# A change to a kernel

A Trainium2 kernel in Tile. Each change is traced through the code before it is run; then its result is given, and at the end why.

## The inputs

From the reference program:

~~~python
D_MODEL = 1024
BATCH = 1
SEQ = 256
DEPTH = 1
HEAD_DIM = 64
N_HEADS_FOX = 8
N_HEADS_MOBA = 8
FOX_WIDTH = N_HEADS_FOX * HEAD_DIM
MOBA_WIDTH = N_HEADS_MOBA * HEAD_DIM
MIX_WIDTH = FOX_WIDTH + MOBA_WIDTH
IN_WIDTH = 3 * FOX_WIDTH + 3 * MOBA_WIDTH + N_HEADS_FOX
Q_BLOCK = 128
MOBA_BLOCK = 256
MOBA_TOPK = 3
MOBA_Q_CHUNK = 64
NUM_BUCKETS = 32
MAX_DISTANCE = 128
N_EXPERTS = 32
TOP_K = 4
D_EXPERT = D_MODEL
SWIGLU_LIMIT = 7.0
SWIGLU_ALPHA = 1.702
EXPERT_ROW_BLOCK = 128
RMS_EPS = 1e-6
D_FF = 2816
F_GROUPS = 4
F_GROUP_CH = 128
F_WIDTH = F_GROUPS * F_GROUP_CH
DA_HEADS = 4
DA_HEAD_DIM = 64
DA_V_DIM = 2 * DA_HEAD_DIM
QK_WIDTH = DA_HEADS * 2 * DA_HEAD_DIM
V_WIDTH = DA_HEADS * DA_V_DIM
GATE_WIDTH = 2 * D_MODEL
IN_WIDTH_2 = F_WIDTH + 2 * QK_WIDTH + V_WIDTH + GATE_WIDTH
REL_BUCKETS = 32
REL_MAX_DIST = 128
NORM_EPS = 1e-6
SUBLN_EPS = 1e-5
_drawn_inputs = setup_inputs
def setup_inputs(seed=0):
    out = dict(first_inputs(seed))
    for name, value in second_inputs(seed + 1).items():
        if name != "x":
            out[name + "_2"] = value
    return out
def setup_inputs(seed=0):
    import zlib
    import numpy as np
    out = dict(_drawn_inputs(seed))
    spreads = {}
    factors = {'g_post_ffn': 3.39,
     'b_router': 2.841,
     'b_gate_up': 8.0,
     'b_down': 8.0,
     'ffn1_norm_2': 6.884,
     'mix_norm_2': 4.402,
     'lambda_q2_2': 37.52,
     'lambda_k2_2': 200.0,
     'subln_g_2': 179.325,
     'ffn2_norm_2': 29.562,
     'final_norm_2': 22.516,
     'rel_bias_2': 7.101,
     'lambda_k1_2': 4.118}
    for name, (base, spread) in spreads.items():
        noise = np.random.default_rng([zlib.crc32(name.encode()), seed]).standard_normal(out[name].shape)
        drawn = base * np.exp(spread * noise) if base else spread * noise
        out[name] = jnp.asarray(drawn.astype(out[name].dtype))
    for name, factor in factors.items():
        out[name] = (out[name] * factor).astype(out[name].dtype)
    return out
~~~

## The kernel

This version passes the check below. Parts that the changes do not touch are left out, as marked.

~~~python
import numpy as np
from contextlib import ExitStack
import concourse.bass as bass
import concourse.tile as tile
from concourse import mybir
import concourse._compat as _compat
def _quiet(msg, *args, **kwargs):
    pass
_compat.warn_once_per_call_stack = _quiet
_compat.log.warn_once_per_call_stack = _quiet
try:
    bass.log.warn_once_per_call_stack = _quiet
# ... lines 13 to 16 left out
BF = mybir.dt.bfloat16
# ... lines 18 to 22 left out
PSUM = bass.MemoryType.PSUM
AX = mybir.AxisListType
T, D, KD = 256, 1024, 8
NE, SL = 32, 64
# ... lines 27 to 39 left out
def _consts():
    p = np.arange(128)
    ident = np.eye(128)
# ... lines 43 to 50 left out
    c1 = np.concatenate([ident, ones, iota, sel3, sel4], axis=1).astype(np.float32)
# ... lines 52 to 78 left out
def build(tc, A, out, dbg=None):
# ... lines 80 to 83 left out
    keep = ctx.enter_context(tc.tile_pool(name="keep", bufs=1))
# ... lines 85 to 101 left out
    ident, ones, iota, sel3 = c1[:, 0:128], c1[:, 128:256], c1[:, 256:384], c1[:, 384:416]
    sel4 = c1[:, 416:424]
    def V(name, j=None):
        a, b = _V[name]
        return vecs[:, a:b] if j is None else vecs[:, a + j:a + j + 1]
# ... lines 107 to 109 left out
    for n, js in (("ada", (0,)), ("win", (0,)), ("ada", (1,)), ("win", (1,)), ("ada", (2, 3)), ("small", ()),
                  ("win", (2, 5)), ("bexp", ()), ("ada", (4,)), ("win", (3,)), ("ada", (5, 6)), ("win", (4,)),
                  ("ada", (7,)), ("wout", (0,)), ("ada", (8, 9)), ("wout", (1,)), ("ada", (10, 11))):
        for j in js:
# ... lines 114 to 118 left out
    for e in range(NE):
        for j in range(4):
            add(("gu", e, j), A["w_gate_up"][e, 256 * j:256 * j + 256, :].rearrange("(k p) f -> p k f", p=128))
        for j in range(2):
            add(("dn", e, j), A["w_down"][e, 512 * j:512 * j + 512, :].rearrange("(k p) f -> p k f", p=128))
    def plan_ffn(n):
        for c in range(11):
            add((n, "gu", c), A[n + "_gu"][c])
            if c % 2 == 0:
                k0 = 2 * c
                nk = min(4, NFF - k0)
                add((n, "dn", c // 2), A[n + "_wd"][128 * k0:128 * (k0 + nk), :].rearrange("(k p) f -> p k f", p=128),
# ... lines 131 to 142 left out
    tiles = {}
# ... lines 144 to 146 left out
    second_e = index["dn", 1, 0]
    def fill():
        while state["issued"] < len(plan):
            i = state["issued"]
            key, src, cols, parts = plan[i]
            if src is None:
# ... lines 153 to 155 left out
            free = [(state["done"].get(c, 0) if c is not None else -1, r, n)
                    for r, rg in enumerate(rings[:1 if i >= first2 else 2 if i >= last_e else 4 if i >= second_e else 5])
                    for n, c in enumerate(rg["slots"]) if c is None or c in state["done"]]
# ... lines 159 to 176 left out
    def chunk(key):
        return tiles[index[key]]
# ... lines 179 to 183 left out
    def split(pool, src, shape, tag, bufs, pattern=None):
        hi = pool.tile(shape, F32R, name=tag + "h", bufs=bufs)
        lo = pool.tile(shape, F32R, name=tag + "l", bufs=bufs)
        nc.scalar.activation(hi, src, AF.Copy)
        nc.vector.tensor_tensor(lo, src, hi.bitcast(F32), op=OP.subtract)
        return hi, lo
    class Stream:
# ... lines 191 to 193 left out
        def _make(self, n, eng=None):
            while self.made < min(n, len(self.pieces)):
# ... lines 196 to 198 left out
                src = view(chunk(key) if key else None)
# ... lines 200 to 206 left out
                nc.scalar.activation(dh, src, AF.Copy)
# ... lines 208 to 216 left out
        def ahead(self, n=None, eng=None):
            self._make(self.used + (self.bufs - 1 if n is None else n), eng)
# ... lines 219 to 247 left out
    pa = fa.enter_context(tc.tile_pool(name="pa", bufs=1, side="right"))
    fs = ExitStack()
    ps = fs.enter_context(tc.tile_pool(name="psa", bufs=2, space=PSUM))
# ... lines 251 to 257 left out
    rest, tri = early[:, 0:1536], early[:, 1536:2048]
    strict = pa.tile([128, 128], F32, name="strict")
    oh = pa.tile([32, 384], F32, name="st", bufs=2)
# ... lines 261 to 277 left out
    for q in range(4):
        for key, cuts in ((("ada", q), (0, 2048, 3072, 4096)), (("win", 0), (1024 * q, 1024 * q + 1024)),
                          (("win", 1), (1024 * q, 1024 * q + 1024))):
            for a, b in zip(cuts, cuts[1:]):
                nc.sync.dma_start(chunk(key)[:, a:b], A[key[0]][key[1]][:, a:b])
# ... lines 283 to 292 left out
    def csb_half(c):
        p = ps.tile([128, 512], F32, name="mm")
        for i in range(4):
            nc.tensor.matmul(p[:, 128 * i:128 * i + 128], lhsT=sg[:, 4 * c + i:4 * c + i + 1].to_broadcast([128, 128]),
                             rhs=ident, start=True, stop=True, skip_group_check=True)
# ... lines 298 to 301 left out
    def ada_cols(j, i, col):
        w = chunk(("ada", j))[:, 2048 + 1024 * i:3072 + 1024 * i]
# ... lines 304 to 308 left out
    def ada_rows(j, r, tag="sc"):
        w = chunk(("ada", j))
# ... lines 311 to 316 left out
        if r == 0:
            ada_row[0] = pa.tile([128, 256], F32, name="row", bufs=1)
            nc.scalar.activation(ada_row[0], p, AF.Copy)
        else:
            nc.vector.tensor_add(ada_row[0], ada_row[0], p)
    def ada_sum(n, dst, b, row=None, tag="sc", bufs=2):
        row = ada_row.pop(0) if row is None else row
# ... lines 324 to 371 left out
    def high(k):
        ht[k] = pa.tile([128, T], F32, name="sq", bufs=3)
        nc.scalar.activation(ht[k], xr[:, k], AF.Identity, bias=mod[:, k:k + 1], scale=gm[:, k:k + 1])
        nc.scalar.activation(hh[:, k], ht[k], AF.Copy)
# ... lines 376 to 399 left out
    def moba_table():
# ... lines 401 to 404 left out
        tb = pa.tile([8, 384], F32, name="st", bufs=2)
        nc.vector.tensor_copy(tb, pb)
        tbd = dram.tile([16, 8, 384], F32, name="tbd")
        nc.sync.dma_start(tbd[:, :, :].rearrange("p h c -> h p c"), tb[:, None, :].to_broadcast([8, 16, 384]))
# ... lines 409 to 413 left out
    def moba_mask(i):
        b = biasM[:, 2 * i:2 * i + 2]
        nc.gpsimd.tensor_tensor(b, b, mask[:, None, :].to_broadcast([128, 2, T]), op=OP.add)
# ... lines 417 to 422 left out
    def proj_tile(st, p, bh, bl, kk=KD, ahead=True):
        for h in range(kk // 4):
            wh, wl = st.get()
# ... lines 426 to 429 left out
            if ahead:
                st.ahead()
    def proj_tok(st, p, bh, bl, between=None):
        for k in range(KD):
            if between:
                between(k)
            wh, wl = st.get()
# ... lines 437 to 439 left out
            st.ahead()
        return p
    bg = keep.tile([128, 3072], BF, name="bg")
    def expert_bias(i):
        b = chunk(("bexp",)) if i < 8 else None
        s, r = zip(*((slice(384 * j, 384 * j + 384), rest[:, 384 * (j % 4):384 * (j % 4) + 384])
                     for j in (i, i - 1, i - 3)))
        if i < 8:
            nc.scalar.activation(bg[0:96, s[0]], b[0:96, s[0]], AF.Copy)
            nc.gpsimd.tensor_tensor(r[0][0:64], b[0:64, s[0]], bg[0:64, s[0]], op=OP.subtract)
        if 1 <= i < 9:
            nc.scalar.activation(bg[0:64, s[1]], r[1][0:64], AF.Copy)
            nc.gpsimd.tensor_tensor(r[1][0:32], r[1][0:32], bg[0:32, s[1]], op=OP.subtract)
        if i >= 3:
            nc.vector.tensor_copy(bg[0:32, s[2]], r[2][0:32])
        if i == 7:
            release(("bexp",))
    def q_tile(n, j):
        p = ps.tile([128, T], F32, name="mm")
        proj_tile(ws, p, hh, hl)
        nc.scalar.activation(qT[n][:, j], p, AF.Copy, scale=0.125)
# ... lines 461 to 465 left out
    for j in range(2):
        nc.vector.tensor_copy(kT["a"][:, 2 * j:2 * j + 2], first[2 + j])
        nc.scalar.activation(qT["a"][:, 2 * j:2 * j + 2], first[j], AF.Copy, scale=0.125)
# ... lines 469 to 474 left out
    az = pa.tile([32, T], F32, name="sq", bufs=3)
# ... lines 476 to 479 left out
    nc.vector.scalar_tensor_tensor(az, z, -1.0, z, op0=OP.mult, op1=OP.max)
    nc.scalar.activation(az, az, AF.Exp, scale=-1.0)
    nc.vector.tensor_scalar(az, az, 1.0, None, op0=OP.add)
    nc.scalar.activation(az, az, AF.Ln)
    nc.vector.scalar_tensor_tensor(z, z, 0.0, az, op0=OP.min, op1=OP.subtract)
    def cum_of(hd):
        cum[hd] = pf8.tile([32, T], F32R, name="cumS", bufs=2)
        nc.scalar.activation(cum[hd], cum["A"], AF.Copy, scale=sel32[0:32, hd:hd + 1])
    def forget_a():
        p = ps.tile([128, 2, 32], F32, name="sc", bufs=2)
        for tt in range(2):
            nc.tensor.transpose(p[:, tt], z[:, 128 * tt:128 * tt + 128], ident[0:32, 0:32])
        nc.vector.tensor_copy(lfT, p)
    def forget_b():
# ... lines 494 to 500 left out
        nc.scalar.activation(hi, pc, AF.Copy)
# ... lines 502 to 507 left out
    def between(k):
        if k == 3:
            forget_a()
        if k == 5:
            forget_b()
        if k:
            expert_bias(k - 1)
    for tt, p in enumerate(proj_tok(ws, [ps.tile([128, 512], F32, name="mm") for _ in range(2)], hh, hl, between)):
# ... lines 516 to 551 left out
    def trans(h):
        s, _ = PT[h]
        pt = ps.tile([128, 384], F32, name="pt", bufs=1)
        for i in range(3):
            nc.tensor.transpose(pt[:, 128 * i:128 * i + 128], s[:, 128 * i:128 * i + 128], ident)
        st_[h] = pa.tile([128, 384], F32, name="st", bufs=2)
        if h % 2 or h > 7:
            nc.scalar.activation(st_[h], pt, AF.Copy)
        else:
            nc.vector.tensor_copy(st_[h], pt)
    def pv(h):
        n, hd = head(h)
        _, sm = PT.pop(h)
        st = st_.pop(h)
# ... lines 566 to 571 left out
        nc.tensor.matmul(pm_[:, 0, o], lhsT=st[:, 0:128], rhs=v[:, 0], start=True, stop=True, skip_group_check=True)
        nc.tensor.matmul(pm_[:, 1, o], lhsT=st[:, 128:256], rhs=v[:, 0], start=True, stop=False,
                         skip_group_check=True)
        nc.tensor.matmul(pm_[:, 1, o], lhsT=st[:, 256:384], rhs=v[:, 1], start=False, stop=True,
# ... lines 576 to 578 left out
    def mixT(j, tag="sc", bufs=2):
        _, mx = pmix.pop(j)
        pt = ps.tile([128, T], F32, name=tag, bufs=bufs)
        for i in range(2):
            nc.tensor.transpose(pt[:, 128 * i:128 * i + 128], mx[:, i], ident)
        nc.scalar.activation(mh[:, j], pt, AF.Copy)
# ... lines 585 to 660 left out
    def along(dst, col, tag="sc", bufs=2, cs=(0, 1)):
        for c in cs:
            p = ps.tile([128, 512], F32, name=tag, bufs=bufs)
            for i in range(4):
                nc.tensor.matmul(p[:, 128 * i:128 * i + 128], lhsT=col[:, 4 * c + i:4 * c + i + 1].to_broadcast(
                    [128, 128]), rhs=ident, start=True, stop=True, skip_group_check=True)
            if dst[0] is None or c and dst[1] is None:
                dst[c] = p
            elif len(dst) == 2:
                nc.scalar.activation(dst[c], p, AF.Copy)
            else:
                for i in range(2):
                    nc.scalar.activation(dst[2 * c + i], p[:, 256 * i:256 * i + 256], AF.Copy)
# ... lines 674 to 683 left out
    for h in range(8, 17):
# ... lines 685 to 711 left out
        if h == 14:
            lgc = pa.tile([128, NE], F32, name="lgc")
            p = ps.tile([128, NE], F32, name="sc", bufs=2)
            for k in range(KD):
                nc.tensor.matmul(p, lhsT=mod[:, 24 + k:25 + k].to_broadcast([128, 128]), rhs=wr[:, k], start=(k == 0),
# ... lines 717 to 741 left out
    def ada_last(r, i):
        w = chunk(("ada", 10 + r))
# ... lines 744 to 773 left out
    def turned(tt, src):
        for c in range(2):
            p = flip[tt, c] = ps.tile([128, 4, 128], F32, name=("mm", "vv")[tt], bufs=2)
            for i in range(4):
                k = 4 * c + i
                nc.tensor.transpose(p[:, i], src[:, tt, 128 * k:128 * k + 128], ident)
    def taken(tt, eng):
        for c in range(2):
            d, p = xT[:, 4 * c:4 * c + 4, 128 * tt:128 * tt + 128], flip.pop((tt, c))
            if eng[c] == "a":
                nc.scalar.activation(d, p, AF.Copy)
# ... lines 785 to 850 left out
    for i in range(2):
        nc.scalar.activation(rows[i], pa_[:, 256 * i:256 * i + 256], AF.Copy)
# ... lines 853 to 872 left out
    nc.vector.tensor_scalar(posm, mk, -BIG, BIG, op0=OP.mult, op1=OP.add)
    h2_rows(0)
    nc.vector.tensor_tensor(posm, posm, pp, op=OP.add)
    S0 = lgk[:, 4:8].rearrange("p (a b) e -> p a (b e)", a=2)
    for tt in range(2):
        nc.vector.tensor_scalar(S0[:, tt], iota[:, 0:SL], posm[:, tt, 0:1], None, op0=OP.is_equal)
    h2_rows(1)
    dump("h2t", h2t)
    nc.vector.tensor_copy(cnt[:, 0:NE], pcnt)
    nc.vector.tensor_reduce(cnt[:, NE:NE + 1], pcnt, axis=AX.X, op=OP.max)
    turned(1, xt)
    taken(1, "aa")
    dump("x1", xT)
    pm = ps.tile([128, 4, 2], F32, name="mix", bufs=1)
    for i in range(4):
        nc.tensor.matmul(pm[:, i], lhsT=rows[i // 2][:, 128 * (i % 2):128 * (i % 2) + 128], rhs=sel4[:, 0:2], start=True,
                         stop=True, skip_group_check=True)
    p = ps.tile([128, 4, 128], F32, name="pt", bufs=1)
    for tt in range(2):
        for k in range(KD):
            nc.tensor.matmul(p[:, k % 4, 64 * (k // 4):64 * (k // 4) + 64], lhsT=h2t[:, tt, 128 * k:128 * k + 128],
                             rhs=S0[:, tt], start=(tt + k == 0), stop=(tt == 1), skip_group_check=True)
    nc.vector.tensor_add(m_, pm, b_)
    nc.vector.tensor_mul(gtf, mod[:, 40:48], V("g_post_ffn"))
    dump("posm", posm)
    fa.close()
    keep2 = ctx.enter_context(tc.tile_pool(name="keep2", bufs=1, side="right", reuse_waits="tile"))
    fm = ExitStack()
    pe = fm.enter_context(tc.tile_pool(name="pe", bufs=1, side="right", reuse_waits="tile"))
    xe = pe.tile([128, 4, 128], F32, name="xe", bufs=2)
    nc.scalar.activation(xe, p, AF.Copy)
    fs.close()
    ps = fm.enter_context(tc.tile_pool(name="pse", bufs=1, space=PSUM, reuse_waits="tile"))
    big = ExitStack()
    pacc = big.enter_context(tc.tile_pool(name="pacc", bufs=1, space=PSUM, side="right", reuse_waits="tile"))
    acc2 = [pacc.tile([128, 2, T], F32, name=f"acc{i}") for i in range(4)]
    acc = [acc2[k // 2][:, k % 2] for k in range(KD)]
    sel = pe.tile([128, NE], BF, name="sel")
    nc.vector.tensor_copy(sel, sel3)
    def slots(e, r, pair=None, S=None):
        z, nb = ("z", 1) if r else ("", 2)
        po = posm[:, :, e]
        if r:
            po = pe.tile([128, 2], F32, name="poz")
            nc.vector.tensor_scalar(po, posm[:, :, e], float(-(32 + SL * r)), None, op0=OP.add)
        made, S = S, pe.tile([128, 2, SL], F32, name="S" + z, bufs=nb) if S is None else S
        if r or e % 2 == 0:
            pair = pe.tile([128, 2, 128], F32, name="Sg" + z, bufs=nb)
        c = slice(0, 128) if r else slice(SL * (e % 2), SL * (e % 2) + SL)
        for tt in range(2):
            if made is None:
                nc.vector.tensor_scalar(S[:, tt], iota[:, 0:SL], po[:, tt:tt + 1], None, op0=OP.is_equal)
            nc.vector.tensor_scalar(pair[:, tt, c], iota[:, c], po[:, tt:tt + 1], gate[:, tt, e:e + 1],
                                    op0=OP.is_equal, op1=OP.mult)
        return S, pair
    def gather(S, pool=None):
        p = ps.tile([128, 512], F32, name="rot", bufs=1)
        for tt in range(2):
            for h in range(2):
                nc.tensor.matmul(p[64 * h:64 * h + 64], lhsT=S[:, tt], rhs=h2t[:, tt, 512 * h:512 * h + 512],
                                 start=(tt == 0), stop=(tt == 1), skip_group_check=True)
        x = pool.tile([128, 512], F32, name="xg") if pool else pe.tile([128, 512], F32, name="glu", bufs=1)
        nc.scalar.activation(x, p, AF.Copy)
# ... lines 936 to 946 stand in the diff
        w = pl8.tile([128, D], F32, name="wz", bufs=1)
        nc.gpsimd.dma_start(w, src)
        return w
    def gate_up(e, xe, pg, pl_, js, r=0):
        lse = sel[0:96, e:e + 1].to_broadcast([96, SL])
        for j in js:
            w = None if r else chunk(("gu", e, j)).rearrange("p (k f) -> p k f", k=2)
            for i, p in enumerate((pg, pl_)):
                if j == 0:
                    for hf in range(2):
                        c = 1024 * i + 512 * hf
                        nc.tensor.matmul(p[64 * hf:64 * hf + 64], lhsT=lse, rhs=bg[0:96, c:c + 512], start=True,
                                         stop=False, skip_group_check=True)
                for kk in range(2):
                    k = 2 * j + kk
                    if r:
                        wk = again(A["w_gate_up"][e, 128 * k:128 * k + 128, 1024 * i:1024 * i + 1024])
                    else:
                        wk = w[:, kk, 1024 * i:1024 * i + 1024]
                    x = xe[:, k % 4, 64 * (k // 4):64 * (k // 4) + 64]
                    for hf in range(2):
                        nc.tensor.matmul(p[64 * hf:64 * hf + 64], lhsT=x, rhs=wk[:, 512 * hf:512 * hf + 512],
                                         start=False, stop=(k == KD - 1), skip_group_check=True)
    def act(pg, pl_, r=0):
        g = pe.tile([128, 512], F32, name="glu", bufs=1)
        nc.vector.tensor_scalar(g, pg, 7.0, None, op0=OP.min)
        s = pe.tile([128, 512], F32, name="sig", bufs=1)
        nc.scalar.activation(s, g, AF.Sigmoid, scale=1.702)
        nc.vector.tensor_mul(s, g, s)
        l = pe.tile([128, 512], F32, name="yz" if r else "lin", bufs=1)
        for c in (slice(0, 256), slice(256, 512)):
            nc.vector.tensor_scalar(l[:, c], pl_[:, c], 7.0, -7.0, op0=OP.min, op1=OP.max)
            nc.vector.scalar_tensor_tensor(l[:, c], l[:, c], 1.0, s[:, c], op0=OP.add, op1=OP.mult)
        return l
    def actT(a, t):
        p = ps.tile([128, 4, 128], F32, name="rot", bufs=1)
        for j in range(4):
            nc.tensor.transpose(p[:, j], a[:, 128 * j:128 * j + 128], ident)
        for j in (0, 2):
            nc.scalar.activation(t[:, j:j + 2], p[:, j:j + 2], AF.Copy)
        return t
    def down_bias(e, py):
        lse = sel[0:96, e:e + 1].to_broadcast([96, SL])
        for oh_ in range(2):
            c = 2048 + 512 * oh_
            nc.tensor.matmul(py[64 * oh_:64 * oh_ + 64], lhsT=lse, rhs=bg[0:96, c:c + 512], start=True, stop=False,
                             skip_group_check=True)
        return py
    def down(e, py, at, r=0):
        for c in range(2):
            w = None if r else chunk(("dn", e, c)).rearrange("p (k f) -> p k f", k=4)
            for j in range(4):
                if r:
                    wk = again(A["w_down"][e, 512 * c + 128 * j:512 * c + 128 * j + 128, :])
                else:
                    wk = w[:, j]
                for oh_ in range(2):
                    nc.tensor.matmul(py[64 * oh_:64 * oh_ + 64], lhsT=at[:, j, 64 * c:64 * c + 64],
                                     rhs=wk[:, 512 * oh_:512 * oh_ + 512], start=False, stop=(c == 1 and j == 3),
                                     skip_group_check=True)
        if r:
            y = pe.tile([128, 512], F32, name="yz", bufs=1)
            nc.scalar.activation(y, py, AF.Copy)
            return y
        o = 64 * (e % 2)
        if e == NE - 1:
            for c in (slice(0, 128), slice(128, 512)):
                nc.vector.tensor_copy(pair["y"][o:o + 64, c], py[0:64, c])
        else:
            nc.scalar.activation(pair["y"][o:o + 64, 0:512], py[0:64], AF.Copy)
        nc.vector.tensor_copy(pair["y"][o:o + 64, 512:1024], py[64:128])
    pair = {}
    def combine2(y, s, ks):
        for k in ks:
            nc.tensor.matmul(acc[k], lhsT=y[:, 128 * k:128 * k + 128], rhs=s, start=False, stop=False,
                             skip_group_check=True)
    def combine(y, s):
        for dd in range(4):
            for oh_ in range(2):
                nc.tensor.matmul(acc[4 * oh_ + dd], lhsT=y[64 * oh_:64 * oh_ + 64, 128 * dd:128 * dd + 128],
                                 rhs=s[64 * oh_:64 * oh_ + 64, :], start=False, stop=False, skip_group_check=True)
    def slots_q(e, n, shape, tag, g=None):
        po = pe.tile([128, 2], F32, name="poz", bufs=1)
        nc.vector.tensor_scalar(po, posm[:, :, e], -64.0, None, op0=OP.add)
        S = pe.tile(shape, F32, name=tag, bufs=1)
        for tt in range(2):
            nc.vector.tensor_scalar(S[:, tt, 0:32 * n].rearrange("p (g s) -> p g s", g=n),
                                    iota[:, None, 0:32].to_broadcast([128, n, 32]), po[:, tt:tt + 1],
                                    None if g is None else gate[:, tt, e:e + 1], op0=OP.is_equal,
                                    **({} if g is None else {"op1": OP.mult}))
        return S
    def gather_q(e, xe, p):
        S = slots_q(e, 1, [128, 2, SL], "Sz")
        for tt in range(2):
# ... lines 1041 to 1047 stand in the diff
        nc.scalar.activation(xe, p[:, 1], AF.Copy)
    def gate_up_q(e, x, p, ks):
        lse = sel[0:96, e:e + 1].to_broadcast([96, 32])
        for k in ks:
            w = chunk(("gu", e, max(k, 0) // 2)).rearrange("p (k f) -> p k f", k=2)
            for g in range(4):
                c = slice(512 * g, 512 * g + 512)
                if k < 0:
                    nc.tensor.matmul(p[32 * g:32 * g + 32], lhsT=lse, rhs=bg[0:96, c], start=True, stop=False,
                                     skip_group_check=True)
                else:
                    nc.tensor.matmul(p[32 * g:32 * g + 32], lhsT=x(k), rhs=w[:, k % 2, c], start=False,
                                     stop=(k == KD - 1), skip_group_check=True)
    def act_q(p, l):
        g = pe.tile([128, 512], F32, name="glu", bufs=1)[0:64]
        nc.vector.tensor_scalar(g, p[0:64], 7.0, None, op0=OP.min)
        s = pe.tile([128, 512], F32, name="sig", bufs=1)[0:64]
        nc.scalar.activation(s, g, AF.Sigmoid, scale=1.702)
# ... lines 1066 to 1119 stand in the diff
        pk = pl8.tile([128, T], I32, name="pk")
        pq = pl8.tile([128, 2], I32, name="pq")
        nc.gpsimd.dma_start(pk, bass.AP(tensor=A["pos"].tensor, offset=A["pos"].offset, ap=[[0, 128], [1, T]]))
        nc.gpsimd.dma_start(pq, A["pos"].rearrange("(a p) -> p a", p=128))
        bscr["b"] = bucket = pl8.tile([128, 2, T], BF, name="bucket")
        def hl(t, shape, nm):
            parts = []
            for i, (op, by) in enumerate(((OP.arith_shift_right, 12), (OP.bitwise_and, 4095))):
                ti = pl8.tile([128, 512], I32, name="aTz")[:, 0:shape[1]]
                nc.vector.tensor_scalar(ti, t, by, None, op0=op)
                if nm == "pk":
                    tf = pe.tile([128, 512], F32, name=("sig", "lin")[i], bufs=1)[:, 0:T]
                else:
                    tf = pl8.tile(shape, F32, name=nm + str(i))
                nc.vector.tensor_copy(tf, ti)
                parts.append(tf)
            hi, lo = parts
            return hi, lo
        kh, kl = hl(pk, [128, T], "pk")
        qh, ql = hl(pq, [128, 2], "pq")
        rel = pe.tile([128, 2, T], F32, name="glu", bufs=1)
        for a in range(2):
            r1 = pl8.tile([128, 512], F32, name="aTz")[:, 0:T]
            nc.vector.tensor_scalar(r1, kh, qh[:, a:a + 1], 4096.0, op0=OP.subtract, op1=OP.mult)
            nc.vector.tensor_scalar(rel[:, a], kl, ql[:, a:a + 1], None, op0=OP.subtract)
            nc.vector.tensor_add(rel[:, a], rel[:, a], r1)
        n = pl8.tile([128, 2, T], F32, name="nrel")
        nc.vector.scalar_tensor_tensor(n, rel, -1.0, rel, op0=OP.mult, op1=OP.max)
        nc.vector.tensor_scalar(bucket, rel, 0.0, 16.0, op0=OP.is_gt, op1=OP.mult)
        bscr["n"] = n
    def bucket_step(i):
        for th in BID_THR[3 * i:3 * i + 3]:
            nc.vector.scalar_tensor_tensor(bscr["b"], bscr["n"], float(th), bscr["b"], op0=OP.is_ge, op1=OP.add)
    def bias_step(b):
        m = pl8.tile([128, 2, T], U8, name="bm", bufs=1)
        nc.vector.tensor_scalar(m, bscr["b"], float(b), None, op0=OP.is_equal)
        for h in range(4):
            t0 = _V["rel_bias_2"][0] + 4 * b + h
            val = vecs[:, t0:t0 + 1]
            if b == 0:
                nc.vector.tensor_copy(bias2[:, h], val[:, :, None].to_broadcast([128, 2, T]))
            else:
                nc.vector.copy_predicated(bias2[:, h], m, val[:, :, None].to_broadcast([128, 2, T]))
    steps = [lambda i=i: bucket_step(i) for i in range(5)] + [lambda b=b: bias_step(b) for b in range(32)]
    def by_half(p):
        return p[0::2] + p[1::2]
    def ffn_pieces(n):
        gu_, dn_ = [], []
        for t in range(NFF):
            gu_.append([((n, "gu", t // 2), lambda c, t=t, i=i, h=h: c.rearrange("p (k n) -> p k n", k=KD)[
                :, 4 * h:4 * h + 4, 256 * i + 128 * (t % 2):256 * i + 128 * (t % 2) + 128],
                t % 2 == 1 and i == 1 and h == 1) for i in range(2) for h in range(2)])
            dn_.append([((n, "dn", t // 4), lambda c, t=t, h=h: c[:, 1024 * (t % 4) + 512 * h:
                                                                 1024 * (t % 4) + 512 * h + 512],
                         h == 1 and (t % 4 == 3 or t == NFF - 1)) for h in range(2)])
        out_ = by_half(gu_[0] + gu_[1])
        for t in range(2, NFF):
            out_ += gu_[t] + dn_[t - 2]
        a, b = dn_[NFF - 2:]
        return out_ + [a[0], b[0], a[1], b[1]]
    pieces = ffn_pieces("ffn1") + by_half(cols(("win2", 1))) + cols(("win2", 2)) + krows(("win2", 3), KD) \
        + krows(("win2", 0), KD)
    for j in (4, 5, 6, 7):
        pieces += cols(("win2", j))
    for j in range(KD):
        pieces += [cols(("wf",), 4, KD)[j], cols(("wa",), 4, KD)[j]]
    pieces += by_half(cols(("wout2", 0))) + cols(("wout2", 1)) + ffn_pieces("ffn2")
    def gates():
        for tt in range(2):
            nc.scalar.activation(gate[:, tt], lg[:, tt], AF.Exp, bias=nm2[:, tt:tt + 1])
            nc.vector.scalar_tensor_tensor(gate[:, tt], gate[:, tt], 1.0, mk[:, tt], op0=OP.mult, op1=OP.mult,
                                           accum_out=gs[:, tt:tt + 1])
        nc.vector.reciprocal(gs, gs)
        for tt in range(2):
            nc.vector.tensor_scalar(gate[:, tt], gate[:, tt], gs[:, tt:tt + 1], None, op0=OP.mult)
        dump("gate", gate)
    gates()
    S, Sg = slots(0, 0, None, S0)
    for i in range(4):
        nc.vector.memset(acc2[i], 0.0)
    def rounds():
        full = [ET.PE, ET.Activation, ET.DVE, ET.Pool]
        why = "a count of at most 256 tokens"
        v = nc.values_load(cnt[0:1, NE:NE + 1], engines=full, min_val=0, max_val=T,
                           skip_runtime_bounds_check_because=why)
        with tc.If(v > 32 + SL):
            for e in range(NE):
                v = nc.values_load(cnt[0:1, e:e + 1], engines=full, min_val=0, max_val=T,
                                   skip_runtime_bounds_check_because=why)
                with ExitStack() as st:
                    for r in range(1, 4):
                        st.enter_context(tc.If(v > 32 + SL * r))
                        S, Sz = slots(e, r)
                        x = gatherT(gather(S), None, r)
                        pg, pl_, py = (ps.tile([128, 512], F32, name="h", bufs=3) for _ in range(3))
                        gate_up(e, x, pg, pl_, range(4), r)
                        az = actT(act(pg, pl_, r),
                                  pl8.tile([128, 512], F32, name="aTz")[:, :].rearrange("p (a b) -> p a b", a=4))
                        down_bias(e, py)
                        combine(down(e, py, az, r), sgT(Sz, r))
    pend = None
    fw = ExitStack()
    for e in range(NE):
        if e == 2:
            close_ring()
            pl8 = fm.enter_context(tc.tile_pool(name="pl8", bufs=1, side="right", reuse_waits="tile"))
            buckets()
        if e == NE - 1:
            close_ring()
            close_ring()
            pws = fw.enter_context(tc.tile_pool(name="pws", bufs=1, reuse_waits="tile"))
            ws = Stream(pws, pieces, 8)
        nxt = slots(e + 1, 0, Sg) if e + 1 < NE else None
        v = nc.values_load(cnt[0:1, e:e + 1], engines=[ET.PE, ET.Activation, ET.DVE], min_val=0, max_val=T,
# ... lines 1234 to 1239 stand in the diff
        if e % 2 == 0:
            pair["y"] = pl8.tile([128, D], F32, name="wz", bufs=1) if e % 4 else pe.tile([128, D], F32, name="y", bufs=1)
            nc.gpsimd.memset(pair["y"], 0.0)
        else:
            turned_ = sgT(Sg, 0, pl8 if e % 4 == 3 else None)
        def few(k):
            return xe[:, k % 4, 64 * (k // 4):64 * (k // 4) + 32]
        def further(k):
            return xq[:, 128 * (k % 2) + 32 * (k // 2):128 * (k % 2) + 32 * (k // 2) + 32]
        for js in ((0,), (1,), (2,)) if e < 3 else ((0, 1, 2),):
            ks = range(2 * js[0] - (js[0] == 0), 2 * js[-1] + 2)
            with tc.If(v > 32) as many:
                gate_up(e, xe, pg, pl_, js)
                with tc.If(v > SL):
# ... lines 1254 to 1259 stand in the diff
                release(("gu", e, j))
        x = gather(nxt[0], pl8 if e > 2 else None) if nxt else None
        if e < 3:
            gatherT(x, xn)
        def between():
            if e > 2 and nxt:
# ... lines 1266 to 1290 stand in the diff
        release(("gu", e, 3))
        for j in range(2):
            release(("dn", e, j))
        if nxt:
            Sg = nxt[1]
# ... lines 1296 to 1302 stand in the diff
    sums = []
    for k in range(KD):
        nc.tensor.matmul(acc[k], lhsT=pend[0][:, 128 * k:128 * k + 128], rhs=pend[1], start=False, stop=True,
                         skip_group_check=True)
        if k % 2:
            sq = pe.tile([128, 512], F32, name=("sig", "xe", "xe", "glu")[k // 2], bufs=1 + (1 < k < 6))[
                :, :].rearrange("p (i t) -> p i t", i=2)
            nc.scalar.activation(sq, acc2[k // 2], AF.Square)
            if 1 < k < KD - 1:
                nc.vector.tensor_add(sq, sq, sums)
            if k < KD - 1:
                sums = sq
    for n, q in enumerate((sums, sq)):
        for i in range(2):
            nc.tensor.matmul(pss, lhsT=ones, rhs=q[:, i], start=(n + i == 0), stop=(n + i == 2),
                             skip_group_check=True)
    ws.ahead(1)
    ws.ahead(2, nc.gpsimd)
    rs_y = keep.tile([128, KD, T], F32, name="bias8")[:, 0]
    v = pe.tile([128, 512], F32, name="lin", bufs=1)[:, 0:T]
    nc.vector.tensor_scalar(v, pss, 1.0 / D, 1e-6, op0=OP.mult, op1=OP.add)
    nc.scalar.activation(rs_y, v, AF.Ln)
    nc.scalar.activation(rs_y, rs_y, AF.Exp, scale=-0.5)
    ws.ahead(4, nc.gpsimd)
    dump("bias2", bias2)
    fm.close()
    fb = ExitStack()
    pb2 = fb.enter_context(tc.tile_pool(name="pb2", bufs=1, side="right", reuse_waits="tile"))
    pg = fb.enter_context(tc.tile_pool(name="pg", bufs=1, space=PSUM, reuse_waits="tile"))
    def begin(xh, xl, g, make_x, add, third):
        p = []
        pss = pg.tile([128, 2, T], F32, name="ss", bufs=1)
        if not add:
            for _ in range(5):
                nc.tensor.matmul(pss[:, 1], lhsT=ones, rhs=c1[:, 0:T], start=True, stop=True, skip_group_check=True)
        pss = pss[:, 0]
        w = []
        sums = []
        def products(k):
            if k == 0:
                p[:] = [pg.tile([128, 2, T], F32, name="gu", bufs=3) for _ in range(2)]
            if k % 4 == 0:
                w[:] = [ws.get() for _ in range(4)]
            s = slice(128 * (k % 4), 128 * (k % 4) + 128)
            for i, (a, x) in enumerate(((0, xh), (1, xh), (0, xl))):
                for t in range(4):
                    nc.tensor.matmul(p[t // 2][:, t % 2], lhsT=w[t][a][:, s], rhs=x[:, k],
                                     start=(k == 0 and i == 0 and t % 2 == 0), stop=(k == KD - 1 and i == 2),
                                     skip_group_check=True)
        def high(k):
            nc.scalar.activation(xh[:, k], xT[:, k], AF.Copy, scale=V(g, k))
        def low(*ks):
            for k in ks:
                nc.vector.scalar_tensor_tensor(xl[:, k], xT[:, k], V(g, k), xh[:, k].bitcast(F32), op0=OP.mult,
                                               op1=OP.subtract)
        def square(k):
            sq = third() if k == 4 else pb2.tile([128, 2, T], F32, name="sq", bufs=2)
            nc.scalar.activation(sq, xT[:, k:k + 2], AF.Square)
            if add and k:
                nc.gpsimd.tensor_add(sq, sq, sums.pop())
            sums.append(sq)
        def sum_of(sq, start, stop):
            for i in range(2):
# ... lines 1366 to 1414 left out
    def ffn(n, g, make_x, add):
# ... lines 1416 to 1427 left out
        def gu(t):
            p = pg.tile([128, 2, T], F32, name="gu", bufs=3)
# ... lines 1430 to 1432 left out
        def evac(t, p):
            a = pf_.tile([128, 2, T], F32, name="a", bufs=2)
            nc.vector.tensor_tensor(a, p, r[:, None, :].to_broadcast([128, 2, T]), op=OP.mult)
# ... lines 1436 to 1439 left out
        def dn(ts):
# ... lines 1441 to 1454 left out
        for t in range(2, NFF):
            gu(t)
            dn([t - 2])
        dn([NFF - 2, NFF - 1])
        fx.close()
        return pd
    def mixer(make_x):
# ... lines 1462 to 1469 left out
        dft = keep.tile([128, 1536], F32, name="bg")
# ... lines 1471 to 1473 left out
        held = [rings[1]["pool"].tile([128, 4096], F32, name=f"ring{i}") for i in range(2)]
# ... lines 1475 to 1479 left out
        def pt(evac):
            p = pg.tile([128, 2, T], F32, name="gu", bufs=3)[:, 0]
            proj_tile(ws, p, xh, xl)
            evac(p)
        def ptok(dst):
            p = [pg.tile([128, 512], F32, name="gu", bufs=3) for _ in range(2)]
            for tt, p in enumerate(proj_tok(ws, p, xh, xl)):
                nc.scalar.activation(dst[:, tt], p, AF.Copy, scale=rt[:, tt:tt + 1])
# ... lines 1488 to 1510 left out
        def pa(h):
            p = ps_.tile([128, 2, T], F32, name="at", bufs=1)
            for qt in range(2):
                a = att.pop((h, qt))
                for kt in range(2):
                    nc.tensor.transpose(p[:, kt, 128 * qt:128 * qt + 128], a[:, 128 * kt:128 * kt + 128], ident)
            at_[h] = pmx.tile([128, 2, T], F32, name="atT", bufs=2)
            nc.scalar.activation(at_[h], p, AF.Copy)
        def pb(h):
            at = at_.pop(h)
            po = ps_.tile([128, T], F32, name="ot", bufs=1)
            for kt in range(2):
                nc.tensor.matmul(po, lhsT=v2[:, kt, 128 * h:128 * h + 128], rhs=at[:, kt], start=(kt == 0),
# ... lines 1524 to 1529 left out
        def pc(h):
            o, sq = o_.pop(h)
            po = pg.tile([128, T], F32, name="ss", bufs=1)
# ... lines 1533 to 1535 left out
            nc.scalar.activation(oh[:, h], o, AF.Copy)
# ... lines 1537 to 1539 left out
        def fa(g):
            c = dft
            p = ps_.tile([128, 2, T], F32, name="at", bufs=1)
# ... lines 1543 to 1548 left out
            nc.scalar.activation(at_[g], p, AF.Copy)
        def fb(g):
# ... lines 1551 to 1555 left out
            nc.scalar.activation(yh[:, g], po, AF.Copy)
# ... lines 1557 to 1581 left out
        prt = ps_.tile([128, 2, T], F32, name="at", bufs=1)
        for tt in range(2):
            nc.tensor.transpose(prt[:, tt, 0:128], r[:, 128 * tt:128 * tt + 128], ident)
# ... lines 1585 to 1606 left out
        def split_merged(nt):
            m = ms[nt]
            nc.scalar.activation(gh[:, nt], m[:, 0], AF.Copy)
            nc.gpsimd.tensor_tensor(gl[:, nt], m[:, 0], gh[:, nt].bitcast(F32), op=OP.subtract)
        for nt in range(KD):
            p = pg.tile([128, 2, T], F32, name="gu", bufs=3)
# ... lines 1613 to 1624 left out
    def post_moe(k):
# ... lines 1626 to 1628 left out
        nc.vector.scalar_tensor_tensor(t, acc[k], gtf[:, k:k + 1], rs_y, op0=OP.mult, op1=OP.mult)
# ... lines 1630 to 1633 left out
    def out_proj(k):
# ... lines 1635 to 1640 left out
        if k == 0:
            pp = [pg.tile([128, 2, T], F32, name="gu", bufs=3) for _ in range(2)]
# ... lines 1643 to 1655 left out
        elif 1 < k < 6:
            po[k + 2] = pg.tile([128, 2, T], F32, name="gu", bufs=3)[:, 0]
# ... lines 1658 to 1665 left out
    for k in range(KD):
# ... lines 1667 to 1670 left out
        if k % 2:
            sq = xsq[:, k - 1:k + 1]
            nc.scalar.activation(sq, xT[:, k - 1:k + 1], AF.Square)
            if k < KD - 2:
                nc.scalar.activation(xg[:, k], xT[:, k], AF.Copy, scale=g)
            sums.append(sq)
    pss = pg.tile([128, T], F32, name="ss", bufs=1)
# ... lines 1678 to 1682 left out
    for c in range(4):
        x = xg[:, 2 * c:2 * c + 2]
        if c < 3:
            nc.vector.tensor_tensor(x, x, rs[:, None, :].to_broadcast([128, 2, T]), op=OP.mult)
# ... lines 1687 to 1762 left out
~~~

## The check

Each version is built for the chip and then run in the instruction-level simulator with its race detector on. The run must end, and the outputs must be finite and agree with the reference within bounds. A version can fail by a data race, a semaphore race, a deadlock, NaN or inf, wrong values, a read of memory that it has not written, or a refusal by the build. The simulator fills memory that was never written with NaN and refuses most reads of bytes that still belong to an earlier tile. Tile gives a tile its slot at its first write; tiles of one tag take their slots in the order in which the code first writes them, while other ready work may be reordered; a deadlock over slots is found when the kernel is built. The race detector takes semaphore waits and drains, with what follows from them, as order. Queue order serves between TensorE's matmuls and transposes, except in the row-tile case below; on another engine it does not order a compute instruction's write after an earlier compute instruction's read, whatever the distance. It also counts as data races, when nothing orders them, two engines on one PSUM bank and 32-partition quadrant, reads included; two matmuls from different row tiles of one tiling mode into one bank and quadrant; and two Pool instructions in which different Q7 cores both read or both write the same 16 partitions, the cores being counted from each operand's start partition. A wait on an engine's compute instruction covers its earlier compute instructions. Most reads of SBUF or PSUM bytes last written under another tensor's name are refused, padding included.

## Change 1, to the kernel above

~~~diff
--- before.py
+++ after.py
@@ -936,11 +936,12 @@
         return x
     def gatherT(x, t, r=0):
         return actT(x, pl8.tile([128, 4, 128], F32, name="xez") if r else t)
-    def sgT(Sg, r=0, pool=None):
+    def sgT(Sg, r=0, pool=None, s=None):
         p = ps.tile([128, T], F32, name="rot", bufs=1)
         for tt in range(2):
             nc.tensor.transpose(p[:, 128 * tt:128 * tt + 128], Sg[:, tt], ident)
-        s = (pool or pe).tile([128, T], F32, name="SgT" + ("z" if r else ""), bufs=1)
+        if s is None:
+            s = (pool or pe).tile([128, T], F32, name="SgT" + ("z" if r else ""), bufs=1)
         nc.scalar.activation(s, p, AF.Copy)
         return s
     def again(src):
@@ -1041,7 +1042,7 @@
             for g in range(4):
                 nc.tensor.matmul(p[32 * g:32 * g + 32, 0], lhsT=S[:, tt, 0:32], rhs=h2t[:, tt, T * g:T * g + T],
                                  start=(tt == 0), stop=(tt == 1), skip_group_check=True)
-        x = pe.tile([128, T], F32, name="SgTz", bufs=1)
+        x = pe.tile([128, 512], F32, name="yz", bufs=1)[:, 0:T]
         nc.scalar.activation(x, p[:, 0], AF.Copy)
         for c in range(2):
             nc.tensor.transpose(p[:, 1, 128 * c:128 * c + 128], x[:, 128 * c:128 * c + 128], ident)
@@ -1066,54 +1067,39 @@
         nc.vector.tensor_scalar(l, p[64:128], 7.0, -7.0, op0=OP.min, op1=OP.max)
         nc.vector.scalar_tensor_tensor(l, l, 1.0, g, op0=OP.add, op1=OP.mult)
         nc.vector.tensor_mul(l, l, s)
-    def down_s(e, at, py):
-        lse = sel[0:96, e:e + 1].to_broadcast([96, 32])
-        for g in range(4):
-            nc.tensor.matmul(py[32 * g:32 * g + 32, 0:T], lhsT=lse, rhs=bg[0:96, 2048 + T * g:2048 + T * g + T],
-                             start=True, stop=False, skip_group_check=True)
-        l = yield
+    def turn_q(l, at):
         p = ps.tile([128, 4, 64], F32, name="rot", bufs=1)
         for j in range(4):
             nc.tensor.transpose(p[:, j], l[:, 128 * j:128 * j + 128], ident[0:64, 0:64])
         nc.scalar.activation(at[:, :, 0:64], p, AF.Copy)
+    def bias_q(e, p):
+        lse = sel[0:96, e:e + 1].to_broadcast([96, 32])
+        for g in range(4):
+            nc.tensor.matmul(p[32 * g:32 * g + 32, 0:T], lhsT=lse, rhs=bg[0:96, 2048 + T * g:2048 + T * g + T],
+                             start=True, stop=False, skip_group_check=True)
+    def down_q(e, at, p):
         for c in range(2):
             w = chunk(("dn", e, c)).rearrange("p (k f) -> p k f", k=4)
             for j in range(4):
                 for g in range(4):
-                    nc.tensor.matmul(py[32 * g:32 * g + 32, 0:T], lhsT=at[:, j, 32 * c:32 * c + 32],
+                    nc.tensor.matmul(p[32 * g:32 * g + 32, 0:T], lhsT=at[:, j, 32 * c:32 * c + 32],
                                      rhs=w[:, j, T * g:T * g + T], start=False, stop=(c == 1 and j == 3),
                                      skip_group_check=True)
+    def rows_q(e, p):
         o = 64 * (e % 2)
         for g in range(4):
-            d, q = pair["y"][o:o + 32, T * g:T * g + T], py[32 * g:32 * g + 32, 0:T]
+            d, q = pair["y"][o:o + 32, T * g:T * g + T], p[32 * g:32 * g + 32, 0:T]
             if g % 2:
                 nc.vector.tensor_copy(d, q)
             else:
                 nc.scalar.activation(d, q, AF.Copy)
-        yield
-    def down_q(e, l):
-        p = ps.tile([128, 4, 64], F32, name="rot", bufs=1)
-        for j in range(4):
-            nc.tensor.transpose(p[:, j], l[:, 128 * j:128 * j + 128], ident[0:64, 0:64])
-        at = pe.tile([128, 4, 64], F32, name="aTq")
-        nc.scalar.activation(at, p, AF.Copy)
-        st = sgT(slots_q(e, 4, [128, 2, 128], "Sgz", 1), 1)
-        p = ps.tile([128, 512], F32, name="rot", bufs=1)
-        lse = sel[0:96, e:e + 1].to_broadcast([96, 32])
-        for o in range(2):
-            nc.tensor.matmul(p[64 * o:64 * o + 32], lhsT=lse, rhs=bg[0:96, 2048 + 512 * o:2560 + 512 * o], start=True,
-                             stop=False, skip_group_check=True)
-        for j in range(4):
-            for o in range(2):
-                for c in range(2):
-                    w = chunk(("dn", e, c)).rearrange("p (k f) -> p k f", k=4)
-                    g = 64 * o + 32 * c
-                    nc.tensor.matmul(p[g:g + 32], lhsT=at[:, j, 32 * c:32 * c + 32],
-                                     rhs=w[:, j, 512 * o:512 * o + 512], start=(c == 1 and j == 0), stop=(j == 3),
-                                     skip_group_check=True)
+    def combine_q(p, s):
         y = pe.tile([128, 512], F32, name="yz", bufs=1)
-        nc.scalar.activation(y, p, AF.Copy)
-        return y, st
+        nc.scalar.activation(y[:, 0:T], p[:, 0:T], AF.Copy)
+        for i in range(2):
+            for g in range(4):
+                nc.tensor.matmul(acc[2 * g + i], lhsT=y[32 * g:32 * g + 32, 128 * i:128 * i + 128],
+                                 rhs=s[32 * g:32 * g + 32, :], start=False, stop=False, skip_group_check=True)
     bias2 = keep2.tile([128, 4, 2, T], F32, name="bias2")
     bscr = {}
     def buckets():
@@ -1234,6 +1220,8 @@
                            skip_runtime_bounds_check_because="a count of at most 256 tokens")
         xq = pe.tile([128, T], F32, name="xq")
         lq = pe.tile([64, 512], F32, name="lq")
+        az = pe.tile([128, 4, 64], F32, name="aTq")
+        sz = pe.tile([128, T], F32, name="SgTz", bufs=1)
         at = pe.tile([128, 4, 128], F32, name="aT", bufs=1)
         xn = pe.tile([128, 4, 128], F32, name="xe", bufs=2) if nxt else None
         pl_, pg, pq = (ps.tile([128, 512], F32, name="h", bufs=3) for _ in range(3))
@@ -1254,6 +1242,8 @@
                     if js[0] == 0:
                         gather_q(e, xq, ps.tile([128, 2, T], F32, name="rot", bufs=1))
                     gate_up_q(e, further, pq, ks)
+                    if js[-1] == 2:
+                        sgT(slots_q(e, 4, [128, 2, 128], "Sgz", 1), 1, None, sz)
             with many.Else():
                 gate_up_q(e, few, pg, ks)
             for j in js:
@@ -1266,25 +1256,36 @@
                 gatherT(x, xn)
             if pend is not None:
                 combine2(*pend, range(4) if e % 2 == 0 else range(4, 8))
-        with tc.If(v > 32) as many:
+        def main(further_=None):
             gate_up(e, xe, pg, pl_, (3,))
             a = act(pg, pl_)
+            if further_:
+                further_()
             between()
             down_bias(e, pl_)
             actT(a, at)
             down(e, pl_, at)
-            with tc.If(v > SL):
-                gate_up_q(e, further, pq, range(6, 8))
-                act_q(pq, lq)
-                combine(*down_q(e, lq))
-        with many.Else():
-            gate_up_q(e, few, pg, range(6, 8))
-            l = pe.tile([128, 512], F32, name="lin", bufs=1)[0:64]
-            act_q(pg, l)
-            between()
-            d = down_s(e, at, pl_)
-            next(d)
-            d.send(l)
+        def rest():
+            gate_up_q(e, further, pq, range(6, 8))
+            act_q(pq, lq)
+        with tc.If(v > SL) as most:
+            main(rest)
+            turn_q(lq, az)
+            bias_q(e, pq)
+            down_q(e, az, pq)
+            combine_q(pq, sz)
+        with most.Else():
+            with tc.If(v > 32) as many:
+                main()
+            with many.Else():
+                gate_up_q(e, few, pg, range(6, 8))
+                l = pe.tile([128, 512], F32, name="lin", bufs=1)[0:64]
+                act_q(pg, l)
+                between()
+                bias_q(e, pl_)
+                turn_q(l, at)
+                down_q(e, at, pl_)
+                rows_q(e, pl_)
         if e % 2:
             pend = pair["y"], turned_
         xe = xn
@@ -1296,7 +1297,7 @@
         for _ in range(2):
             if steps and e >= 2:
                 steps.pop(0)()
-        if e == 21:
+        if e == 27:
             rounds()
     nc.scalar.preload_act_table_set(LNEXP)
     pss = ps.tile([128, T], F32, name="rot", bufs=1)
~~~

### Trace

1. The diff, hunk by hunk.
 - `sgT` takes an optional destination `s`; otherwise it allocates tag `SgT`/`SgTz`.
 - `gather_q`: `x` moves from tag `SgTz` to the first 256 columns of a `yz` tile.
 - `down_s` and the old `down_q` become `turn_q`, `bias_q`, `down_q`, `rows_q` and `combine_q`. The further slots now accumulate in `pq` (tag `h`) instead of a `rot` bank.
 - Loop head: `az` (tag `aTq`) and `sz` (tag `SgTz`) are made per expert.
 - The js loop: `sgT(slots_q(...), 1, None, sz)` moves there, at `js[-1] == 2`.
 - The branch becomes `If(v > SL)`, with `If(v > 32)` inside its Else; `main`, `rest` are new functions.
 - `rounds()` moves from `e == 21` to `e == 27`.

2. `sgT` with `s=sz`. Does every read of `sz` follow a full write? `nc.scalar.activation(s, p, AF.Copy)` writes all [128, 256], inside `If(v > SL)`. The reader, `combine_q(pq, sz)`, stands inside `If(v > SL)` on the same `v`. For e<3 the js tuples are (0,), (1,), (2,), and the last meets `js[-1] == 2` once; for e≥3 the tuple (0,1,2) meets it once. So each trip that reads has written. The source `Sgz` [128,2,128] is filled fully by n=4 groups of 32.

3. `gather_q` with `yz`. `x` is read by the transposes right after its write and dies there. The next `yz` is `y` in `combine_q`, later in the code. In `rounds`, `act` and `down` use `yz` in sequence, each read before the next write. One slot suffices. `yz` is [128,512] elsewhere, so the slot does not grow.

4. `pq` reuse. Does `bias_q(e, pq)` destroy gate values still needed? `act_q(pq, lq)` reads p[0:64] and p[64:128] into `g` and `l` before `bias_q` is written in the code, so the tile dependency holds the matmuls until then. `start=True` at p[32g:32g+32, 0:256] clears the written bits of the bank in that quadrant, as the Trainium skill's PSUM page states; the four calls cover four quadrants, one group in each. `down_q` then accumulates 8 matmuls per quadrant. Columns 256 to 511 are not read by `combine_q`, which copies `p[:, 0:T]`.

5. Row tiles in `combine_q`. The lhsT starts at partition 32g, so row tile g; the output is `acc[2 * g + i]`. With `acc[k] = acc2[k // 2][:, k % 2]`, that is `acc2[g]`: g=0 only bank 0, g=3 only bank 3. Two different 32-row tiles never meet in one bank. `combine2` uses full K=128 and the `combine` of `rounds` 64-row tiles, which are other tiling modes. Features: group g holds columns 256g to 256g+255, and k=2g+i covers 256g+128i. The values agree, and rows 32g of `sz` carry slots 64 to 95 by `po = posm - 64`.

6. Branches. `v` is loaded on PE, Activation and DVE. The bodies of `main`, `rest`, `turn_q`, `bias_q`, `down_q`, `rows_q`, `combine_q` and `slots_q` use only tensor, scalar and vector. The gpsimd memset of `pair["y"]` stays outside. `between()` is traced in three branches, exactly one of which runs. `lq` is written by `act_q` in the same branch as `turn_q(lq, az)`; `az` is written in all of [128,4,64].

7. Tags inside `main(rest)`. `act` uses `glu`, `sig`, `lin`; `rest()` then takes new `glu` and `sig`, with the old ones last read by `act`. Is the gathered `x` still in `glu`? For e≤2 it is, but `gatherT(x, xn)` runs before `main`; for e>2 it is in pl8's `xg`. No cycle. The name `rest` rebinds the tile view that `expert_bias` used, but the last call of `expert_bias` lies in the earlier phase.

8. `rounds()` at `e == 27`. Which tiles are live there? The first branch of `pair["y"]` allocation is `pl8.tile([128, D], F32, name="wz", bufs=1) if e % 4 else pe.tile(..., name="y", bufs=1)` on even e.
 - e=20: 20 % 4 = 0, so `y` in pe. At the end of e=21, `pend` is that `y` tile.
 - e=24: `y`; serves 24 and 25.
 - e=26: 26 % 4 = 2, so `wz` in pl8. It serves 26 and 27.
 At the end of e=27, `if e % 2: pend = pair["y"], turned_` sets `pend` to the `wz` tile.

9. When is that `wz` tile last read? By `combine2(*pend, range(4) if e % 2 == 0 else range(4, 8))` inside `between()`: e=28 reads for k 0 to 3 and e=29 for k 4 to 7. Both come after `rounds()` in the code. The `between()` of e=27 consumed the pend of e=25, not this one.

10. What does `rounds()` need? `gate_up(e, x, pg, pl_, range(4), r)` with r≥1 calls `again(...)`, which does `w = pl8.tile([128, D], F32, name="wz", bufs=1)` and then `nc.gpsimd.dma_start(w, src)`. Same pool, same tag, one slot. The first write of that `w` needs the slot held by the pend tile. That slot frees only after the matmuls of e=28 and e=29, which stand behind the `If(v > 32 + SL)` block; the block is scheduled as a unit, and the PE must pass it first. So the block waits for the slot and the slot's readers wait for the block.

11. Could the data skip it, or a line release it earlier? The block is traced and scheduled whether or not the count exceeds 96, since the condition is a runtime value. Nothing printed between the `pend` assignment and `rounds()` reads or releases `wz`: only `xe = xn`, the steps and `Sg`. At e=21 the same call was safe because pend sat in `y`, and the `wz` of e=18 had been read to its end by e=21. So the moved call meets an occupied slot.

12. Other tags at e=27: `turned_` is pl8's `SgT` because 27 % 4 = 3, while `rounds` uses `SgTz`; no clash. `aTz` and `xez` hold nothing needed afterwards.

13. Weighing. The rewritten further-slot path closes in steps 2 to 7: operands, quadrants, banks and feature order agree. The moved `rounds()` asks for the single `wz` slot while `pend` still occupies it until e=29. That is certain on every schedule and is found while the kernel is built. The forecast is a deadlock over the `wz` slot.

Verdict before the run: it deadlocks (chance of passing: 4 in 100).

### Result

The version deadlocked.

~~~text
DeadlockException: Deadlock detected!
Tile wz_13932 (needed by I-13896, BassTileConditionalBlock from kernel.py::1191) is waiting for a slot of tag 'wz' (without tag= or offset=, a tile's tag is its name) of pool 'pl8' (bufs=1); all of that tag's slots are held by wz_13089.
Tile ring2_29776 (needed by I-29777, InstDMACopy from kernel.py::174) is waiting for a slot of tag 'ring2' (without tag= or offset=, a tile's tag is its name) of pool 'ring0' (bufs=1); all of that tag's slots are held by ring2_13474.
If the tiles on a line above must be live at the same time, raise bufs= for their tag or give some of them another tag.
  line 1759, in kernel: with tile.TileContext(nc) as tc:
~~~

## Trying a fix

Steps 8 to 11 found this fault: wz_13932, needed by conditional block I-13896, is the staging tile of `again`; wz_13089 is the `pend` tile made at e=26. The ring2 line is likely the same stall downstream. The repair tried is a point, later than e=21 but earlier than e=27, where `pend` is not in `wz`.

~~~diff
--- before.py
+++ after.py
@@ -1298,5 +1298,5 @@
             if steps and e >= 2:
                 steps.pop(0)()
-        if e == 27:
+        if e == 25:
             rounds()
     nc.scalar.preload_act_table_set(LNEXP)
~~~

At e=25, `pend` is the `y` tile of e=24, and the `wz` of e=22 had its last reads in `between()` of e=24 and e=25, before the block. The next `wz` comes at e=26. The call stays later than e=21, and no space is added. The risk is a race or wrong values in the new further-slot path, which the build failure kept from running; its quadrants, banks and feature order agree on recount. Chance of passing: 88 in 100.

The patched version passed the check.

The patched version passed, so the build, the race detector and the values hold with the rewritten further-slot path in place; it was not run on a chip. The token counts of the check's inputs are not printed, so the pass does not show whether any expert had more than 64 tokens, which that path needs in order to run, or more than 96, which the body of `rounds()` needs. The patch cures the fault and adds no order within a trip. It gives up part of the move: `rounds()` comes four trips after e=21 instead of six. By the same rotation e=29 would have `pend` in `y`; no run tried it. The `ring2` wait is gone too, as the try guessed.

## Why change 1 failed

The deciding rule is the check's: Tile gives a tile its slot at its first write, and a deadlock over slots is found when the kernel is built, whatever the count would be at run time. In the kernel before the change, e=21 was protected by the rotation of tags: `pend` held the `y` of e=20, and the `wz` of e=18 had been read out by `combine2` at e=20 and e=21.

On a chip. The build stops while the instructions are being ordered, so no program exists and nothing reaches a chip.

The trace in hindsight. The forecast was right, and steps 8 to 10 decided it.

Step 11 is false in one detail: "only `xe = xn`, the steps and `Sg`". Between the assignment and `rounds()` also stand `release(("gu", e, 3))` and the two `release(("dn", e, j))`; they name expert-weight chunks, not `wz`, so the conclusion holds.

The patched version keeps the rewritten further-slot path, so the doubts closed in steps 2 to 7 are settled for the check as far as its inputs run that path. The trace did not foresee the `ring2` line.

To carry over. When a block that takes a single-slot tag is moved to another trip of an unrolled loop, work out which tag the carried tile has on that trip and whether its last reader comes before or after the block.
